# A change to a kernel

A Trainium2 kernel in raw Bass. Each change is traced through the code before it is run; then its result is given, and at the end why.

## The inputs

From the reference program:

~~~python
D_MODEL = 1024
BATCH = 1
SEQ = 512
DEPTH = 1
D_MIX = D_MODEL
D_A = D_MIX // 2
D_B = D_MIX - D_A
CHUNK = 128
H_A = 4
HD_A = D_A // H_A
H_B = 4
HD_B = D_B // H_B
CONV_W = 31
D_FF = 4 * D_MODEL
IN_COLS = 2 * D_A + 2 * D_B
EPS = 1e-6
HEAD_DIM = 64
DSA_HEADS = 8
DIFF_HEADS = 4
DIFF_DIM = 64
IDX_HEADS = 8
IDX_DIM = 64
TOPK_MAX = 256
D_FF_2 = 4 * D_MODEL
ROPE_THETA = 10000.0
Q_BLOCK = 128
NEG = -1e30
DSA_W = DSA_HEADS * HEAD_DIM
DIFF_W = DIFF_HEADS * 2 * DIFF_DIM
MIX_W = DSA_W + DIFF_W
IN_SIZES = (DSA_W, DSA_W, DSA_W,
            IDX_HEADS * IDX_DIM, IDX_DIM, IDX_HEADS,
            DIFF_W, DIFF_W, DIFF_W)
IN_COLS_2 = int(sum(IN_SIZES))
SPLIT_POINTS = tuple(int(v) for v in np.cumsum(IN_SIZES)[:-1])
f32 = jnp.float32
_drawn_inputs = setup_inputs
def setup_inputs(seed=0):
    out = dict(first_inputs(seed))
    for name, value in second_inputs(seed + 1).items():
        if name != "x":
            out[name + "_2"] = value
    return out
def setup_inputs(seed=0):
    import zlib
    import numpy as np
    out = dict(_drawn_inputs(seed))
    spreads = {}
    factors = {'sgu_ln_g': 9.54,
     'sgu_ln_b': 23.607,
     'conv_ln_b': 3.391,
     'g_post_mix_2': 3.989,
     'g_pre_mlp_2': 12.617,
     'g_post_mlp_2': 45.136,
     'g_diff_sub_2': 12.129,
     'lambda_q1_2': 43.528,
     'lambda_k1_2': 200.0,
     'lambda_q2_2': 2.781,
     'sgu_b': 3.059}
    for name, (base, spread) in spreads.items():
        noise = np.random.default_rng([zlib.crc32(name.encode()), seed]).standard_normal(out[name].shape)
        drawn = base * np.exp(spread * noise) if base else spread * noise
        out[name] = __import__('jax').numpy.asarray(drawn.astype(out[name].dtype))
    for name, factor in factors.items():
        out[name] = (out[name] * factor).astype(out[name].dtype)
    return out
~~~

## The kernel

This version passes the check below. Parts that the changes do not touch are left out, as marked.

~~~python
from contextlib import ExitStack
import math
import numpy as np
import concourse.bass as bass
from concourse import mybir
F32 = mybir.dt.float32
F32R = mybir.dt.float32r
ALU = mybir.AluOpType
ACT = mybir.ActivationFunctionType
P = 128
D = 1024
S = 512
KT = D // P
TB = S // P
FF = 4 * D
FT = FF // P
FH = FT // 2
TAPS = 31
PAD = TAPS - 1
POOL_TAPS = 10
HEADS = 8
HD = 64
# ... lines 23 to 25 left out
NEG = -1e30
TAKEN = -3e38
LAM_INIT = 0.8 - 0.6 * math.exp(0.0)
IDX_SCALE = (8 ** -0.5) * (64 ** -0.5)
# ... lines 30 to 35 stand in the diff
C_OUT1 = C_U + 4
C_FF1 = C_OUT1 + 8
C_IDXK = C_FF1 + 4 * FH
C_QI = C_IDXK + 1
# ... lines 40 to 43 left out
C_QK = C_VA + 4
C_OUT2 = C_QK + 8
C_FF2 = C_OUT2 + 8
CHUNKS = C_FF2 + 4 * FH
E_V, E_U, E_OUT1 = 8, 12, 16
E_FF1 = E_OUT1 + 16
E_P2 = E_FF1 + 2 * FH
# ... lines 51 to 56 left out
DIFF_TILES = DIFF_HEADS * TB
PAIRS = HEADS // 2
TILES = DIFF_TILES + PAIRS * TB
SPREAD_AT = {14: 0, 15: 1, 19: 2, 20: 3}
HIGH_AT = {16: 0, 17: 1, 19: 2, 20: 3}
# ... lines 62 to 67 stand in the diff
QK_EVICTED = (0, 0, 0, 1, 2, 3, 4, 6)
MOVES_AFTER = {C_QK + 10: 6, C_QK + 12: 7, C_QK + 13: 8, C_QK + 15: 9}
def part_at(n):
    if n < 10:
# ... lines 72 to 75 left out
def pieces_at(n):
    if n < min(PIECES):
        return range(0)
    first = sum(PIECES.get(m, 3) for m in range(min(PIECES), n))
    return range(first, first + PIECES.get(n, 3))
# ... lines 81 to 87 left out
def score_columns(n):
    tb = n % TB
    return slice(P, 3 * P) if tb == 1 else slice(0, (tb + 1) * P)
# ... lines 91 to 96 left out
for _name, _n in (("norm1", 8), ("norm2", 8), ("final", 8), ("pre_mix", 8), ("post_mix", 8),
                  ("pre_mlp", 8), ("conv_b", 4), ("conv_g", 4), ("conv_lb", 4),
                  ("diff_g", 1), ("sgu_g", 4), ("sgu_lb", 4), ("conv_w", 4 * TAPS)):
    COLS[_name] = _at
    _at += _n
# ... lines 102 to 107 stand in the diff
        place = [nc.sbuf_base + (-nc.sbuf_base) % 64]
        def size(shape):
            return 4 * int(np.prod(shape[1:]))
        def at(name, shape, dt, offset):
            return nc.alloc_sbuf_tensor_at(name, shape, dt, offset=offset)
        def sb(name, shape, dt=F32):
            offset = place[0]
            place[0] += size(shape) + (-size(shape)) % 32
            return at(name, shape, dt, offset)
        def sem(name):
            return ctx.enter_context(nc.semaphore(name))
        x = sb("x", [P, KT, S])
        xh_at = place[0]
        xh = sb("xh", [P, KT, S], F32R)
        xl_at = place[0]
# ... lines 123 to 128 stand in the diff
        ul_at = place[0]
        ul = sb("ul", [P, FH, S], F32R)
        ident = sb("ident", [P, P])
        ones = sb("ones", [P, P])
# ... lines 133 to 137 left out
        rb = sb("rb", [P, S])
        ss = sb("ss", [P, S])
        sq = [sb(f"sq{i}", [P, S]) for i in range(2)]
        sd = sb("sd", [P, 8])
        totals = sb("totals", [P, TB])
        row_squares = sb("row_squares", [P, 8])
        row_bias = sb("row_bias", [P, TB])
        row_factor = sb("row_factor", [P, 8])
# ... lines 146 to 152 stand in the diff
        mvs = sb("mvs", [P, TB, 8])
        stats = sb("stats", [P, TB, 8])
        max8 = sb("max8", [P, 3, 8])
        wnat = sb("wnat", [P, TB, 32])
# ... lines 157 to 160 left out
        nlam = sb("nlam", [P, 8])
        behind = place[0]
        half = FH // 2 * S * 4
        ug = at("ug", [P, 4, S], F32, uh_at + half)
# ... lines 165 to 170 left out
        rows = at("rows", [P, NROWS], F32, behind)
        mix_shift = at("mix_shift", [P, 4, P], F32, behind + 4 * NROWS)
        gpad = at("gpad", [P, 4, PAD + S], F32, behind + 7296)
        qi = at("qi", [P, 4, S], F32, uh_at)
        ka = at("ka", [P, 4, S], F32, uh_at)
        qd = at("qd", [P, 4, S], F32, uh_at + 8192)
        kd = at("kd", [P, 4, S], F32, uh_at + 16384)
        qa = at("qa", [P, 4, S], F32, uh_at + 24576)
        va = at("va", [P, TB, 512], F32, ul_at)
        vd = at("vd", [P, TB, 512], F32, ul_at + 8192)
        ropey = at("ropey", [P, 2, 2, S], F32, ul_at + 16384)
        probs4 = at("probs4", [P, 4, S], F32, ul_at + 24576)
        ym = at("ym", [P, KT, S], F32, uh_at + 8192)
        y0 = at("y0", [P, TB, 512], F32, behind)
        post = at("post", [P, D], F32, behind + 8192)
# ... lines 186 to 191 stand in the diff
        sinr = at("sinr", [P, S], F32, behind + 12288)
        probs5 = at("probs5", [P, S], F32, behind + 8192)
        probs6 = at("probs6", [P, S], F32, behind + 14336)
        probs = [probs4[:, i] for i in range(4)] + [probs5[:], probs6[:]]
        pT = [[tmp[3], vd[:, 0]], [tmb[2], vd[:, 1]]]
        turn_bank = [3, 0]
        relus = [sq[0], sq[1], tmb[2], tmp[3]]
        kept = [tmb[0], tmb[1], rb, vd[:, 2]]
        assert behind + 16384 <= nc.sbuf_usable_end, (behind + 16384, nc.sbuf_usable_end)
        bank = [ctx.enter_context(nc.psum_tensor(f"bank{i}", [P, S], F32)) for i in range(8)]
# ... lines 202 to 211 left out
        raw_loaded = [sem(f"raw_loaded{i}") for i in range(SLOTS)]
        high_ready, split_ready, chunk_done = sem("high_ready"), sem("split_ready"), sem("chunk_done")
# ... lines 214 to 216 left out
        sums_done, totals_ready, sd_ready, rn_ready, bc_done, bc_used = (
            sem("sums_done"), sem("totals_ready"), sem("sd_ready"), sem("rn_ready"), sem("bc_done"), sem("bc_used"))
        xh_ready, xl_ready, sq_ready, sq_added = sem("xh_ready"), sem("xl_ready"), sem("sq_ready"), sem("sq_added")
        xg_ready, x1_ready, part_done, conv_pool = sem("xg_ready"), sem("x1_ready"), sem("part_done"), sem("conv_pool")
        x1_kept, tap_ready, first_even_done = sem("x1_kept"), sem("tap_ready"), sem("first_even_done")
        evacuated, down_out = sem("evacuated"), sem("down_out")
        dve_chain = sem("dve_chain")
        sig_ready, glu_ready, conv_step = sem("sig_ready"), sem("glu_ready"), sem("conv_step")
        centered, cm_ready, head_sq, silu_ready = (
            sem("centered"), sem("cm_ready"), sem("head_sq"), sem("silu_ready"))
        u_ready, v_stats, v_std, v_factor, v_normed = (
            sem("u_ready"), sem("v_stats"), sem("v_std"), sem("v_factor"), sem("v_normed"))
        mix_sums, mix_shifts, mixed, mix_shifted, mix_used = (
            sem("mix_sums"), sem("mix_shifts"), sem("mixed"), sem("mix_shifted"), sem("mix_used"))
# ... lines 231 to 236 stand in the diff
        tables_scaled, rope_step, rope_ready = sem("tables_scaled"), sem("rope_step"), sem("rope_ready")
        rope_moved = [sem("rope_moved_even"), sem("rope_moved_odd")]
        ki_ready, ki_moved, wi_transposed, wnat_ready = (
            sem("ki_ready"), sem("ki_moved"), sem("wi_transposed"), sem("wnat_ready"))
        logit_done, relu_out, score_step, top_step = (
            sem("logit_done"), sem("relu_out"), sem("score_step"), sem("top_step"))
        scores_done, shifted, exp_done, probs_ready, turned, pT_ready, pv_done, o_kept = (
            sem("scores_done"), sem("shifted"), sem("exp_done"), sem("probs_ready"), sem("turned"),
            sem("pT_ready"), sem("pv_done"), sem("o_kept"))
        lam_exp, eps_scaled = sem("lam_exp"), sem("eps_scaled")
        ym_gained, y_scaled, x4_ready, x4_kept = (
            sem("ym_gained"), sem("y_scaled"), sem("x4_ready"), sem("x4_kept"))
        post_loaded, x4_turned, x4_moved, rows_done = (
            sem("post_loaded"), sem("x4_turned"), sem("x4_moved"), sem("rows_done"))
        first_squares, first_bias, first_gained, last_squares, last_root, last_factor, last_gained, first_scaled = (
# ... lines 252 to 257 stand in the diff
        @block.sync
        def _(sp):
            stream = a["wstream"]
            for k in range(KT):
                if k == 0:
                    sp.dma_start(raw[0][:, 0:512], stream[0][:, 0:512]).then_inc(half_loaded, 16)
                sp.dma_start(x[:, k], a["xT"][k]).then_inc(x_loaded[k], 16)
                if k == 3:
                    sp.dma_start(raw[0][:, 512:], stream[0][:, 512:]).then_inc(raw_loaded[0], 16)
                if k == 4:
                    sp.dma_start(raw[1][:], stream[1]).then_inc(raw_loaded[1], 16)
            for c in (2, 3):
                sp.dma_start(raw[c][:], stream[c]).then_inc(raw_loaded[c], 16)
            def load_rounds(first, last):
                with sp.Fori(first, last) as i:
                    for c in range(SLOTS):
                        sp.wait_ge(split_ready, i * SLOTS + (c - SLOTS + 1))
                        sp.dma_start(raw[c][:], stream[bass.ds(i * SLOTS + c, 1), :, :].rearrange("a p n -> (a p) n")
                                     ).then_inc(raw_loaded[c], 16)
            def load(n):
                sp.wait_ge(split_ready, n - SLOTS + 1)
                sp.dma_start(raw[n % SLOTS][:], stream[n]).then_inc(raw_loaded[n % SLOTS], 16)
            def move_rope(g, dst, m):
                sp.wait_ge(rope_ready, g + 1)
                if g == 7:
                    sp.wait_ge(logit_done, 24)
                for hh in range(4):
                    for part in range(2):
                        p0 = 64 * (hh % 2) + 32 * part
# ... lines 287 to 293 stand in the diff
                    g = MOVES_AFTER[n]
                    move_rope(g, (qa, ka)[g % 2], (g - 6) // 2)
            load_rounds(moving + 3, CHUNKS // SLOTS)
            for n in range(CHUNKS // SLOTS * SLOTS, CHUNKS):
                load(n)
            def store(t, d):
                ds = slice(512 * d, 512 * d + 512)
                sp.dma_start(a["out"][t][:, ds], x4rows[:, t, ds]).then_inc(stored, 16)
            for t in range(TB):
                sp.wait_ge(result, t + 1)
                store(t, 1)
                if t:
                    sp.wait_ge(pool_result, t)
# ... lines 307 to 311 left out
        def _(pool):
# ... lines 313 to 327 left out
            def high(c):
                nc.gpsimd.tensor_scalar(wh[c][:], raw[c][:], 1.0, 1.0, ALU.mult, ALU.mult).then_inc(high_ready, 1)
            def low(c):
                nc.gpsimd.tensor_tensor(wl[c][:], raw[c][:], wh[c][:].bitcast(F32), ALU.subtract
                                        ).then_inc(split_ready, 1)
# ... lines 333 to 354 left out
            def split_rounds(first, last):
                with pool.Fori(first, last) as i:
                    for c in range(SLOTS):
                        pool.wait_ge(raw_loaded[c], i * 16 + 16)
                        pool.wait_ge(chunk_done, i * SLOTS + (c - SLOTS + 1))
                        pool.sem_inc(slot_open, 1)
                        high(c)
                        pool.wait_ge(high_ready, i * SLOTS + (c + 1))
                        low(c)
# ... lines 364 to 382 left out
            def conv_taps(n):
                for t in range(pool_taps[0], pool_taps[0] + n):
                    src, w = gpad[:, 3, t:t + S], col("conv_w", 3 * TAPS + t)
# ... lines 386 to 396 left out
            def x4_squares():
# ... lines 398 to 400 left out
                for k in range(2, KT):
                    pool.wait_ge(sq_ready, done + k + 1)
                    pool.wait_ge(sq_added, done + k)
                    nc.gpsimd.tensor_tensor(ss[:], ss[:], sq[k % 2][:], ALU.add).then_inc(sq_added, 1)
# ... lines 405 to 408 left out
                           C_OUT1 + 3: (lambda: head_low(1), ),
                           C_OUT1 + 4: (lambda: conv_taps(POOL_TAPS - 8),),
                           C_OUT1 + 6: (lambda: head_low(2),)}
            for n in range(SLOTS, C_FF1):
# ... lines 413 to 420 stand in the diff
                    head_low2(0)
                    head_low2(1)
            split_rounds(last_round + 1, (C_FF2 + 3) // SLOTS)
            second_round = (C_FF2 + 3) // SLOTS
# ... lines 425 to 428 left out
            split_rounds(second_round + 1, CHUNKS // SLOTS)
# ... lines 430 to 436 left out
        def _(pe):
            mm = nc.tensor.matmul
            def three(out, wh_, wl_, mh, ml, start, stop):
                mm(out, wh_, mh, start=start, stop=False)
                mm(out, wh_, ml, start=False, stop=False)
                return mm(out, wl_, mh, start=False, stop=stop)
            def chunk_transposed(s, out, mh, ml, operand=None, tiles0=0, start=True, stop=True, hooks={},
                                 tokens=slice(0, S)):
                for k in range(8):
                    if operand is not None:
                        pe.wait_ge(operand[0], operand[1] + k + 1)
                    ks = slice(k * P, k * P + P)
                    last = three(out, wh[s][:, ks], wl[s][:, ks], mh[:, tiles0 + k, tokens], ml[:, tiles0 + k, tokens],
                                 start and k == 0, stop and k == 7)
                    if k in hooks:
                        hooks[k]()
                last.then_inc(chunk_done, 1)
# ... lines 454 to 473 left out
            def several(n0, banks, tiles0, between=None, evacuated_before=None, lag=0):
                for turn in range(8 + lag * (len(banks) - 1)):
                    for c, b in enumerate(banks):
# ... lines 477 to 480 left out
                        ks = slice(k * P, k * P + P)
# ... lines 482 to 516 left out
            def head_sums(h):
                at = 4 * (h % 2)
# ... lines 519 to 666 left out
            def feed_first(c0, e0, xl0, i, squares, together, between=None):
                several(c0, range(together), xl0, between, evacuated_before=e0 - 4)
                sums_at, spread_at = (0, 2) if i == 5 else (2, 4)
                norms = {sums_at: lambda: norm_sums(i, ss, 0, sq_added, squares),
                         spread_at: lambda: norm_spread(i)}
                for c in range(together, 4):
                    pe.wait_ge(split_ready, c0 + c + 1)
                    pe.wait_ge(evacuated, e0 + c - 3)
# ... lines 675 to 688 stand in the diff
                        pe.wait_ge(split_ready, dn0 + c + 1)
                        if kk == 0 and h:
                            pe.wait_ge(down_out, 8 * h + o - 1)
                        chunk_transposed((dn0 + c) % SLOTS, bank[4 + o][:], uh, ul, tiles0=8 * kk,
                                         operand=(ul_ready, ul0 + h * FH + 8 * kk) if o == 0 else None,
                                         start=kk == 0, stop=kk == 1)
                    with pe.Fori(1, 4) as r:
                        for c in range(4):
                            o, kk = divmod(c, 2)
                            pe.wait_ge(split_ready, r * 4 + (dn0 + c + 1))
                            if kk == 0:
                                pe.wait_ge(down_out, r * 2 + (8 * h + o - 1))
# ... lines 701 to 828 left out
            def project_part(c, k0, k1):
                out, slot = bank[QK_BANKS[c]], (C_QK + c) % SLOTS
# ... lines 831 to 833 left out
                for k in range(k0, k1):
                    ks = slice(k * P, k * P + P)
# ... lines 836 to 910 left out
            for h in range(2):
                up0 = C_FF2 + 2 * FH * h
# ... lines 913 to 924 left out
        def _(act):
# ... lines 926 to 1030 left out
            for k in range(KT):
                act.wait_ge(x1_ready, k + 1)
                A(xh[:, k], x1_bank[k % 4][:], ACT.Copy, scale=col("norm2", k)).then_inc(xh_ready, 1)
                A(x[:, k], x1_bank[k % 4][:], ACT.Copy).then_inc(x1_kept, 1)
                act.wait_ge(x1_kept, k + 1)
# ... lines 1036 to 1041 stand in the diff
                for h in range(2):
                    with act.Fori(0, FH // 4) as r:
                        for c in range(4):
                            act.wait_ge(evacuated, r * 4 + (e0 + h * FH + c + 1))
                            if u0 or h:
                                act.wait_ge(ul_ready, r * 4 + (u0 + h * FH + c - 3))
# ... lines 1048 to 1054 stand in the diff
                A(xh[:, k], x[:, k], ACT.Copy, scale=fgp[:, k:k + 1]).then_inc(xh_ready, 1)
                square(x[:, k])
                square(x[:, k], scale=col("final", k))
# ... lines 1058 to 1060 left out
            act.wait_ge(lam_dots, 2)
            A(nlam[:, 2:4], nlam[:, 0:2], ACT.Exp).then_inc(lam_exp, 1)
            act.wait_ge(tables_scaled, 2)
            norm_rb(6, rb)
            norm_rb(7, rb2)
            def move_rope(g, dst, m):
# ... lines 1067 to 1109 left out
            def exp(n):
                diff, h, tb = tile_of(n)
                N = (tb + 1) * P
                for e in range(2):
                    slot = 2 * (n % 3) + e
# ... lines 1115 to 1143 left out
            def step(n):
# ... lines 1145 to 1169 left out
                if n > DIFF_TILES + TB and n % TB == 1 or n == TILES:
                    pair = (n - DIFF_TILES - 1) // TB - (n != TILES)
# ... lines 1172 to 1230 left out
        def _(dve):
            V = nc.vector
            chain = [0]
            def link(ins):
                chain[0] += 1
                ins.then_inc(dve_chain, 1)
                dve.wait_ge(dve_chain, chain[0])
            def mul(out, p, q):
                return V.tensor_tensor(out, p, q, ALU.mult)
# ... lines 1240 to 1300 left out
            def conv(taps):
                for i in range(steps[0], steps[0] + taps):
                    j, t = DVE_TAPS[i]
                    first = t - (POOL_TAPS if j == 3 else 0)
# ... lines 1305 to 1308 left out
                    acc = conv_acc[i % 2][:]
                    src = gpad[:, j, t:t + S]
# ... lines 1311 to 1317 left out
                    else:
                        out = (conv_o if t % 2 else conv_a)[:, j % 2] if t >= TAPS - 2 else acc
                        ins = V.scalar_tensor_tensor(out=out, in0=src, scalar=w, in1=acc, op0=ALU.mult, op1=ALU.add)
# ... lines 1321 to 1497 left out
            def hidden(h, e0, u0, up0, b0=0):
                with dve.Fori(0, FH // 4) as r:
                    for c in range(4):
                        dve.wait_ge(chunk_done, r * 4 + (up0 + c + 1))
                        if u0 or h:
                            dve.wait_ge(uh_ready, r * 4 + (u0 + h * FH + c - 3))
                        V.scalar_tensor_tensor(out=tmp[c][:], in0=bank[b0 + c][:], scalar=0.0, in1=rb[:], op0=ALU.max,
                                               op1=ALU.mult).then_inc(evacuated, 1)
                        dve.wait_ge(uh_ready, r * 4 + (u0 + h * FH + c + 1))
# ... lines 1507 to 1530 stand in the diff
                    add_square(ss, True)
                    add_square(ss2, True)
# ... lines 1533 to 1542 stand in the diff
            link(mul(stats[:, 0, 0:4], rn[:, 0:4], NB[:, 4:8]))
            mul(rn[:, 4:8], stats[:, 0, 0:4], rn[:, 0:4]).then_inc(second_mean, 1)
            dve.wait_ge(sd_ready, 8)
            link(V.reciprocal(stats[:, 1, 0:4], sd[:, 4:8]))
            mul(rn1[:], stats[:, 1, 0:4], rn[:, 0:4]).then_inc(rn_ready, 2)
            dve.wait_ge(bc_done, 7)
            dve.wait_ge(tables_loaded, 32)
            mul(cosr[:], cosr[:], NB[:]).then_inc(tables_scaled, 1)
            mul(sinr[:], sinr[:], NB[:]).then_inc(tables_scaled, 1)
            dve.wait_ge(tables_scaled, 2)
            dve.wait_ge(lam_dots, 2)
            dve.wait_ge(chunk_done, C_IDXK + 1)
# ... lines 1555 to 1591 left out
            def index_scores(i0):
                for i in range(i0, i0 + 4):
# ... lines 1594 to 1600 left out
                    else:
                        dve.wait_ge(score_step, i)
                        ins = V.scalar_tensor_tensor(out=work[:, tb, 0:N], in0=relus[i % 4][:, 0:N], scalar=w,
# ... lines 1604 to 1652 left out
            def shift(n):
# ... lines 1654 to 1658 left out
                for e in range(2):
                    slot = 2 * (n % 3) + e
                    dve.wait_ge(scores_done, 2 * (n + (tb == 0)) + e + 1)
                    V.tensor_tensor_reduce(out=probs[slot][:, 0:N], in0=bank[4 + e][:, score_columns(n)], in1=m,
                                           scale=-ATT_SCALE, scalar=3e38, op0=ALU.add, op1=ALU.min,
                                           accum_out=soft[:, slot:slot + 1]).then_inc(shifted, 1)
            def normalise(n):
                diff, h, tb = tile_of(n)
                N = (tb + 1) * P
                slot = 2 * (n % 3)
# ... lines 1669 to 1689 left out
            def step(n):
# ... lines 1691 to 1718 left out
                if n > DIFF_TILES + TB and n % TB == 2:
                    pair = (n - DIFF_TILES) // TB - 1
# ... lines 1721 to 1818 left out
def kernel(**inputs):
# ... lines 1820 to 1825 left out
    def tiles(w, n):
# ... lines 1827 to 1843 left out
    at = np.cumsum([0, 512, 512, 512, 512, 64, 8, 512, 512, 512])
# ... lines 1845 to 1858 left out
    rows = [f["sgu_b"], f["lambda_q1_2"], f["lambda_k1_2"], f["lambda_q2_2"],
# ... lines 1860 to 1881 left out
~~~

## The check

Each version is built for the chip and then run in the instruction-level simulator with its race detector on. The run must end, and the outputs must be finite and agree with the reference within bounds. A version can fail by a data race, a semaphore race, a deadlock, NaN or inf, wrong values, a read of memory that it has not written, or a refusal by the build. The simulator fills memory that was never written with NaN and refuses most reads of bytes that still belong to an earlier tile. The race detector takes semaphore waits and drains, with what follows from them, as order. Queue order serves between TensorE's matmuls and transposes, except in the row-tile case below; on another engine it does not order a compute instruction's write after an earlier compute instruction's read, whatever the distance. It also counts as data races, when nothing orders them, two engines on one PSUM bank and 32-partition quadrant, reads included; two matmuls from different row tiles of one tiling mode into one bank and quadrant; and two Pool instructions in which different Q7 cores both read or both write the same 16 partitions, the cores being counted from each operand's start partition. A wait on an engine's compute instruction covers its earlier compute instructions. Most reads of SBUF or PSUM bytes last written under another tensor's name are refused, padding included.

## Change 1, to the kernel above

~~~diff
--- before.py
+++ after.py
@@ -30,6 +30,10 @@
 ATT_SCALE = 64 ** -0.5
 SLOTS = 4
 WARM_MIDDLE = 3
+Q = S // 2
+EARLY = slice(0, Q)
+LATE = slice(Q, S)
+PLAIN = 8
 C_GLU = 0
 C_V = C_GLU + 8
 C_U = C_V + 4
@@ -62,6 +66,7 @@
 LOW_AT = {20: 2, 21: 3}
 X3_FROM = 22
 PIECES = {20: 2, 21: 2, 24: 2, 27: 2, 30: 2, 31: 2, 32: 2}
+T_AFTER = (1, 2, 4, 5)
 OUT2_BANKS = (0, 6, 2, 3)
 X1_BANKS = (4, 5, 6, 3)
 QK_BANKS = (0, 1, 2, 0, 1, 2, 0, 2)
@@ -102,6 +107,18 @@
 NCOLS = _at
 ROW_BS, ROW_LAM = 0, S
 NROWS = S + 4 * HD
+def pair_runs():
+    return ((0, PLAIN), (FH // 2 - PLAIN // 2, 2 * FH))
+def pairs_of(h):
+    first, at = pair_runs()[h]
+    last = (FH // 2 - PLAIN // 2) if h == 0 else first + FH // 2
+    return range(first, last)
+def chunk_of(p):
+    first, at = pair_runs()[0 if p < FH // 2 - PLAIN // 2 else 1]
+    return C_FF1 + at + 2 * (p - first)
+def tile_pair(p):
+    f = chunk_of(p) - C_FF1
+    return f if f < FH else f - FH
 def build(nc, a):
     ctx = ExitStack()
     with ctx:
@@ -123,6 +140,7 @@
         xl = sb("xl", [P, KT, S], F32R)
         raw = [sb(f"raw{i}", [P, 1024]) for i in range(SLOTS)]
         wh = [sb(f"wh{i}", [P, 1024], F32R) for i in range(SLOTS)]
+        wl_at = place[0]
         wl = [sb(f"wl{i}", [P, 1024], F32R) for i in range(SLOTS)]
         uh_at = place[0]
         uh = sb("uh", [P, FH, S], F32R)
@@ -146,7 +164,9 @@
         rn = sb("rn", [P, 8])
         rn1 = sb("rn1", [P, TB])
         fgp = sb("fgp", [P, KT])
+        tmp_at = place[0]
         tmp = [sb(f"tmp{i}", [P, S]) for i in range(4)]
+        tmb_at = place[0]
         tmb = [sb(f"tmb{i}", [P, S]) for i in range(4)]
         ss2 = tmp[2]
         rb2 = ss
@@ -186,6 +206,13 @@
         x4b = at("x4b", [P, 4, TB, KT, 32], F32, xh_at)
         x4r = at("x4r", [P, TB, KT, 4, 32], F32, xl_at)
         x4rows = x4r[:].rearrange("p t k b j -> p t (k b j)")
+        pair_buffer3 = at("pair_buffer3", [P, S], F32, wl_at - 2048)
+        first_product = at("first_product", [P, Q], F32, wl_at + 3 * 4096 + 2048)
+        second_sum = at("second_sum", [P, Q], F32, wl_at + 3 * 4096 + 3072)
+        t_high = [at(f"t_high{i}", [P, 4, Q], F32R, o) for i, o in
+                  enumerate((behind, behind + 8192, tmb_at, tmp_at))]
+        t_low = [at(f"t_low{i}", [P, 4, Q], F32R, o + 4096) for i, o in
+                 enumerate((behind, behind + 8192, tmb_at, tmp_at))]
         work = at("work", [P, TB, S], F32, behind)
         ki = at("ki", [P, S], F32, behind + 8192)
         cosr = at("cosr", [P, S], F32, behind + 10240)
@@ -231,6 +258,11 @@
         mixa_high, mixa_low, mixb_high, mixb_low = (
             sem("mixa_high"), sem("mixa_low"), sem("mixb_high"), sem("mixb_low"))
         square_ready, uh_ready, ul_ready = sem("square_ready"), sem("uh_ready"), sem("ul_ready")
+        scaled_part, t_made, t_rounded, t_ready = (
+            sem("scaled_part"), sem("t_made"), sem("t_rounded"), sem("t_ready"))
+        sum_made, sum_rounded, sum_ready = sem("sum_made"), sem("sum_rounded"), sem("sum_ready")
+        product_done, product_kept, part_added = sem("product_done"), sem("product_kept"), sem("part_added")
+        raised = sem("raised")
         natural_done, even_out_done = sem("natural_done"), sem("even_out_done")
         gain_ready, second_mean, lam_dots, x3_ready = (
             sem("gain_ready"), sem("second_mean"), sem("lam_dots"), sem("x3_ready"))
@@ -252,6 +284,12 @@
             sem("first_squares"), sem("first_bias"), sem("first_gained"), sem("last_squares"), sem("last_root"),
             sem("last_factor"), sem("last_gained"), sem("first_scaled"))
         result, pool_result, stored = sem("result"), sem("pool_result"), sem("stored")
+        pair_buffers = [sq[0][:], sq[1][:], ss[:], pair_buffer3[:]]
+        def pair_buffer(p, i):
+            return pair_buffers[2 * (p % 2) + i]
+        def chunk_tile(p):
+            f = chunk_of(p) - C_FF1
+            return f if f < FH else f - FH
         def col(name, k, n=1):
             return cols[:, COLS[name] + k:COLS[name] + k + n]
         block = ctx.enter_context(nc.Block())
@@ -287,7 +325,14 @@
                         sp.dma_start(dst[p0:p0 + 32, 2 * m + hh // 2], ropey[32 * hh:32 * hh + 32, g % 2, part]
                                      ).then_inc(rope_moved[g % 2], 16)
             moving = (C_OUT2 - 1) // SLOTS
-            load_rounds(1, moving)
+            load_rounds(1, (C_FF1 + PLAIN + SLOTS) // SLOTS)
+            for h in range(2):
+                first, last = chunk_of(pairs_of(h)[0]), chunk_of(pairs_of(h)[-1]) + 2
+                for n in range(first + SLOTS, last + SLOTS):
+                    sp.wait_ge(sum_made, 4 * (pairs_of(h)[0] + (n - SLOTS - first) // 2 + 1))
+                    load(n)
+                following = C_FF1 + 2 * FH if h == 0 else moving * SLOTS
+                load_rounds((last + SLOTS) // SLOTS, (following + SLOTS) // SLOTS if h == 0 else moving)
             for n in range(moving * SLOTS, moving * SLOTS + 3 * SLOTS):
                 load(n)
                 if n in MOVES_AFTER:
@@ -413,8 +458,47 @@
                 split_chunk(n)
                 for job in after_chunk.get(n, ()):
                     job()
+            def split_pair(p):
+                n = chunk_of(p)
+                a, b = raw[n % SLOTS], raw[(n + 1) % SLOTS]
+                alone = p == pairs_of(0 if n < C_FF1 + FH else 1)[0]
+                pool.wait_ge(raw_loaded[n % SLOTS], 16 * (n // SLOTS + 1))
+                if alone:
+                    pool.wait_ge(chunk_done, n - 3)
+                else:
+                    pool.wait_ge(product_done, 6 * (p - 1) + 2)
+                nc.gpsimd.tensor_scalar(wh[0][:], a[:], 1.0, 1.0, ALU.mult, ALU.mult).then_inc(high_ready, 1)
+                pool.wait_ge(high_ready, n + 1)
+                nc.gpsimd.tensor_tensor(wl[0][:, 0:512], a[:, 0:512], wh[0][:, 0:512].bitcast(F32), ALU.subtract)
+                nc.gpsimd.tensor_tensor(wl[0][:, 512:], a[:, 512:], wh[0][:, 512:].bitcast(F32), ALU.subtract
+                                        ).then_inc(split_ready, 1)
+                pool.wait_ge(raw_loaded[(n + 1) % SLOTS], 16 * ((n + 1) // SLOTS + 1))
+                pool.wait_ge(chunk_done, n)
+                nc.gpsimd.tensor_scalar(wh[3][:, 0:512], b[:, 512:], 1.0, 1.0, ALU.mult, ALU.mult
+                                        ).then_inc(high_ready, 1)
+                pool.wait_ge(high_ready, n + 2)
+                nc.gpsimd.tensor_tensor(wl[3][:, 0:512], b[:, 512:], wh[3][:, 0:512].bitcast(F32), ALU.subtract
+                                        ).then_inc(split_ready, 1)
+            def split_behind(n0, p, tiles):
+                for c in range(SLOTS):
+                    n = n0 + c
+                    pool.wait_ge(raw_loaded[c], 16 * (n // SLOTS + 1))
+                    if c < 3:
+                        pool.wait_ge(product_done, 6 * p + 2 * c + 2)
+                    else:
+                        pool.wait_ge(chunk_done, n0)
+                        pool.wait_ge(ul_ready, tiles)
+                    high(c)
+                    pool.wait_ge(high_ready, n + 1)
+                    low(c)
             last_round = (C_OUT2 + 3) // SLOTS
-            split_rounds(C_FF1 // SLOTS, last_round)
+            split_rounds(C_FF1 // SLOTS, (C_FF1 + PLAIN) // SLOTS)
+            for h in range(2):
+                for p in pairs_of(h):
+                    split_pair(p)
+                n0 = C_FF1 + 2 * FH * h + FH
+                split_behind(n0, pairs_of(h)[-1], FH * (h + 1))
+                split_rounds(n0 // SLOTS + 1, n0 // SLOTS + FH // SLOTS if h == 0 else last_round)
             for n in range(last_round * SLOTS, last_round * SLOTS + SLOTS):
                 split_chunk(n)
                 if n == C_OUT2 + 3:
@@ -675,14 +759,63 @@
                     if c == 3 and i == 5:
                         pe.wait_ge(xl_ready, xl0 + KT)
                     chunk_transposed((c0 + c) % SLOTS, bank[c][:], xh, xl, hooks=norms if c == together else {})
+            def product(out, slot, part, mh, ml):
+                for k in range(4):
+                    ks = slice(512 * part + k * P, 512 * part + k * P + P)
+                    last = three(out, wh[slot][:, ks], wl[slot][:, ks], mh(k), ml(k), k == 0, k == 3)
+                return last
+            def pair(p, e, alone):
+                n = chunk_of(p)
+                out = [bank[(7 * (p - pairs_of(0 if n < C_FF1 + FH else 1)[0]) + i) % 5][:, EARLY] for i in range(7)]
+                pe.wait_ge(split_ready, n + 1)
+                if alone:
+                    pe.wait_ge(evacuated, e - 3)
+                else:
+                    pe.wait_ge(part_added, 5 * p - 3)
+                product(out[0], 0, 0, lambda k: xh[:, k, EARLY], lambda k: xl[:, k, EARLY]).then_inc(product_done, 1)
+                if alone:
+                    pe.wait_ge(evacuated, e - 2)
+                else:
+                    pe.wait_ge(part_added, 5 * p - 2)
+                product(out[1], 0, 1, lambda k: xh[:, 4 + k, EARLY], lambda k: xl[:, 4 + k, EARLY]
+                        ).then_inc(product_done, 1)
+                if p == 0:
+                    pe.wait_ge(t_ready, 16)
+                pe.wait_ge(sum_ready, 4 * p + 1)
+                if alone:
+                    pe.wait_ge(evacuated, e - 1)
+                else:
+                    pe.wait_ge(part_added, 5 * p)
+                product(out[2], 1, 1, lambda k: t_high[1][:, k], lambda k: t_low[1][:, k]).then_inc(product_done, 1)
+                pe.wait_ge(sum_ready, 4 * p + 2)
+                pe.wait_ge(evacuated, e if alone else e - 1)
+                product(out[3], 1, 0, lambda k: t_high[0][:, k], lambda k: t_low[0][:, k]).then_inc(product_done, 1)
+                pe.wait_ge(sum_ready, 4 * p + 3)
+                pe.wait_ge(evacuated, e)
+                if alone and p:
+                    pe.wait_ge(down_out, 8)
+                product(out[4], 2, 0, lambda k: t_high[2][:, k], lambda k: t_low[2][:, k]).then_inc(product_done, 1)
+                pe.wait_ge(sum_ready, 4 * p + 4)
+                pe.wait_ge(product_kept, p + 1)
+                product(out[5], 2, 1, lambda k: xh[:, 4 + k, LATE], lambda k: xl[:, 4 + k, LATE]
+                        ).then_inc(product_done, 1)
+                pe.wait_ge(split_ready, n + 2)
+                pe.wait_ge(part_added, 5 * p + 1)
+                product(out[6], 3, 0, lambda k: t_high[3][:, k], lambda k: t_low[3][:, k]).then_inc(chunk_done, 2)
             def feed_forward(c0, e0, ul0):
                 for h in range(2):
                     up0 = c0 + 2 * FH * h
-                    with pe.Fori(1 - h, FH // 4) as r:
-                        for c in range(4):
-                            pe.wait_ge(split_ready, r * 4 + (up0 + c + 1))
-                            pe.wait_ge(evacuated, r * 4 + (e0 + h * FH + c - 3))
-                            chunk_transposed((up0 + c) % SLOTS, bank[c][:], xh, xl)
+                    if h == 0:
+                        for c in range(4, PLAIN):
+                            pe.wait_ge(split_ready, up0 + c + 1)
+                            pe.wait_ge(evacuated, e0 + c - 3)
+                            chunk_transposed((up0 + c) % SLOTS, bank[c % 4][:], xh, xl)
+                    for p in pairs_of(h):
+                        pair(p, e0 + h * FH + tile_pair(p), p == pairs_of(h)[0])
+                    if h == 0:
+                        pe.wait_ge(part_added, 5 * pairs_of(h)[-1] + 3)
+                    else:
+                        pe.wait_ge(evacuated, e0 + 2 * FH - 1)
                     dn0 = up0 + FH
                     for c in range(4):
                         o, kk = divmod(c, 2)
@@ -1036,6 +1169,74 @@
                 square(x[:, k])
             norm_sd(5)
             norm_rb(5, rb)
+            def squared(f, src, out, previous=None):
+                A(uh[:, f % FH], src, ACT.Square).then_inc(uh_ready, 1)
+                if previous is not None:
+                    act.wait_ge(ul_ready, previous)
+                A(out, src, ACT.Square).then_inc(square_ready, 1)
+            def scaled_parts(k):
+                act.wait_ge(t_ready, 4 * k)
+                A(bank[4][:, EARLY], x[:, k, EARLY], ACT.Copy, scale=col("norm2", k)).then_inc(scaled_part, 1)
+                A(bank[5][:, EARLY], x[:, 4 + k, LATE], ACT.Copy, scale=col("norm2", 4 + k)).then_inc(scaled_part, 1)
+            def t_round(k):
+                for i, (t, src) in enumerate(((0, bank[4][:, EARLY]), (2, bank[5][:, EARLY]),
+                                              (1, bank[4][:, LATE]), (3, bank[5][:, LATE]))):
+                    act.wait_ge(t_made, 4 * k + (2 if i < 2 else i + 1))
+                    A(t_high[t][:, k], src, ACT.Copy).then_inc(t_rounded, 1)
+            def sum_round(p, i):
+                n = chunk_of(p)
+                alone = p == pairs_of(0 if n < C_FF1 + FH else 1)[0]
+                slot, part, made = ((1, 1, 2), (1, 0, 1), (2, 0, 4), (2, 1, 3))[i]
+                act.wait_ge(sum_made, 4 * p + made)
+                if alone:
+                    act.wait_ge(chunk_done, n - 3 + slot)
+                else:
+                    act.wait_ge(product_done, 6 * (p - 1) + 3 + i)
+                A(wh[slot][:, 512 * part:512 * part + 512], bank[7 - made % 2][:], ACT.Copy).then_inc(sum_rounded, 1)
+            def keep_product(p):
+                first = pairs_of(0 if p < FH // 2 - PLAIN // 2 else 1)[0]
+                act.wait_ge(product_done, 6 * p + 1)
+                if p > first:
+                    act.wait_ge(part_added, 5 * p - 3)
+                A(first_product[:], bank[7 * (p - first) % 5][:, EARLY], ACT.Copy).then_inc(product_kept, 1)
+            def raise_tile(p, i):
+                f = chunk_tile(p) + i
+                act.wait_ge(evacuated, E_FF1 + f + 1)
+                A(pair_buffer(p, i), pair_buffer(p, i), ACT.Relu).then_inc(raised, 1)
+                act.wait_ge(raised, 2 * p + i + 1)
+                A(uh[:, f % FH], pair_buffer(p, i), ACT.Square).then_inc(uh_ready, 1)
+            def square_tile(p, i):
+                f = chunk_tile(p) + i
+                act.wait_ge(ul_ready, f)
+                A(bank[5][:], pair_buffer(p, i), ACT.Square).then_inc(square_ready, 1)
+            for c in range(PLAIN):
+                act.wait_ge(evacuated, E_FF1 + c + 1)
+                A(uh[:, c], sq[c % 2][:], ACT.Square).then_inc(uh_ready, 1)
+                A(sq[c % 2][:], sq[c % 2][:], ACT.Square).then_inc(square_ready, 1)
+                if c in T_AFTER:
+                    scaled_parts(T_AFTER.index(c))
+                    t_round(T_AFTER.index(c))
+                if c == PLAIN - 2:
+                    for i in range(4):
+                        sum_round(0, i)
+            for h in range(2):
+                run = pairs_of(h)
+                if h:
+                    for i in range(4):
+                        sum_round(run[0], i)
+                    act.wait_ge(down_out, 8)
+                for p in run:
+                    keep_product(p)
+                    if p > run[0]:
+                        square_tile(p - 1, 1)
+                    if p < run[-1]:
+                        for i in range(4):
+                            sum_round(p + 1, i)
+                    raise_tile(p, 0)
+                    square_tile(p, 0)
+                    raise_tile(p, 1)
+                square_tile(run[-1], 1)
+            act.wait_ge(chunk_done, C_FF1 + 3 * FH)
             act.dma_start(cosr[:], a["cos"]).then_inc(tables_loaded, 16)
             act.dma_start(sinr[:], a["sin"]).then_inc(tables_loaded, 16)
             def hidden(e0, u0):
@@ -1048,7 +1249,6 @@
                             A(tmb[c][:], tmp[c][:], ACT.Square).then_inc(square_ready, 1)
                             A(uh[:, bass.ds(r * 4 + c, 1), :].rearrange("p a n -> p (a n)"), tmp[c][:], ACT.Square
                               ).then_inc(uh_ready, 1)
-            hidden(E_FF1, 0)
             act.wait_ge(gain_ready, 1)
             for k in range(KT):
                 act.wait_ge(down_out, 8 + k + 1)
@@ -1507,24 +1707,156 @@
                         V.tensor_tensor(ul[:, bass.ds(r * 4 + c, 1), :].rearrange("p a n -> p (a n)"), tmb[c][:],
                                         uh[:, bass.ds(r * 4 + c, 1), :].rearrange("p a n -> p (a n)").bitcast(F32),
                                         ALU.subtract).then_inc(ul_ready, 1)
-            def down_loop(dn0, acc):
-                with dve.Fori(0, 4) as r:
-                    for o in range(2):
-                        dve.wait_ge(chunk_done, r * 4 + (dn0 + 2 * o + 2))
-                        dst = acc[:, bass.ds(r * 2 + o, 1), :].rearrange("p a n -> p (a n)")
-                        V.tensor_tensor(dst, bank[4 + o][:], dst, ALU.add).then_inc(down_out, 1)
-            def down_tile(k, dn0, acc, done0):
-                dve.wait_ge(chunk_done, dn0 + 2 * k + 2)
-                dve.wait_ge(down_out, done0)
-                V.tensor_tensor(acc[:, k], bank[4 + k % 2][:], acc[:, k], ALU.add).then_inc(down_out, 1)
-            hidden(0, E_FF1, 0, C_FF1)
-            down_loop(C_FF1 + FH, x)
-            hidden(1, E_FF1, 0, C_FF1 + 2 * FH)
+            def lam_products():
+                link(mul(tmp[0][:, 0:HD], rows[:, ROW_LAM:ROW_LAM + HD], rows[:, ROW_LAM + HD:ROW_LAM + 2 * HD]))
+                V.reduce_sum(nlam[:, 0:1], tmp[0][:, 0:HD], mybir.AxisListType.X).then_inc(lam_dots, 1)
+                link(mul(tmp[1][:, 0:HD], rows[:, ROW_LAM + 2 * HD:ROW_LAM + 3 * HD], rows[:, ROW_LAM + 3 * HD:]))
+                V.reduce_sum(nlam[:, 1:2], tmp[1][:, 0:HD], mybir.AxisListType.X).then_inc(lam_dots, 1)
+                dve.wait_ge(lam_dots, 2)
+            def t_sums(k):
+                first, second = x[:, k], x[:, 4 + k]
+                g1, g2 = col("norm2", k), col("norm2", 4 + k)
+                t1, t2, t3, t4 = bank[4][:, EARLY], bank[4][:, LATE], bank[5][:, EARLY], bank[5][:, LATE]
+                def scaled_less(out, src, gain, other):
+                    V.scalar_tensor_tensor(out=out, in0=src, scalar=gain, in1=other, op0=ALU.mult, op1=ALU.subtract
+                                           ).then_inc(t_made, 1)
+                def t_rest(t, src, rounded):
+                    dve.wait_ge(t_rounded, 4 * k + rounded)
+                    V.tensor_tensor(t_low[t][:, k], src, t_high[t][:, k].bitcast(F32), ALU.subtract
+                                    ).then_inc(t_ready, 1)
+                dve.wait_ge(scaled_part, 2 * k + 2)
+                scaled_less(t1, first[:, LATE], g1, t1)
+                scaled_less(t3, first[:, LATE], g1, t3)
+                dve.wait_ge(t_made, 4 * k + 2)
+                t_rest(0, t1, 1)
+                scaled_less(t2, second[:, LATE], g2, t1)
+                t_rest(2, t3, 2)
+                dve.wait_ge(t_made, 4 * k + 3)
+                t_rest(1, t2, 3)
+                scaled_less(t4, second[:, EARLY], g2, t2)
+                dve.wait_ge(t_made, 4 * k + 4)
+                t_rest(3, t4, 4)
+            def raws(p):
+                n = chunk_of(p)
+                return raw[n % SLOTS], raw[(n + 1) % SLOTS]
+            def weight_sums_first(p):
+                ra, rbw = raws(p)
+                n = chunk_of(p)
+                for m in (n, n + 1):
+                    dve.wait_ge(raw_loaded[m % SLOTS], 16 * (m // SLOTS + 1))
+                if p:
+                    dve.wait_ge(sum_ready, 4 * p)
+                V.tensor_tensor(bank[6][:], rbw[:, 0:512], rbw[:, 512:], ALU.add).then_inc(sum_made, 1)
+                dve.wait_ge(sum_made, 4 * p + 1)
+                V.tensor_tensor(bank[7][:], bank[6][:], ra[:, 0:512], ALU.subtract).then_inc(sum_made, 1)
+            def weight_sums_last(p):
+                ra, rbw = raws(p)
+                dve.wait_ge(sum_ready, 4 * p + 2)
+                V.tensor_tensor(bank[6][:], ra[:, 512:], bank[7][:], ALU.subtract).then_inc(sum_made, 1)
+                V.tensor_tensor(bank[7][:], bank[7][:], rbw[:, 512:], ALU.subtract).then_inc(sum_made, 1)
+            def weight_rest(p, i):
+                slot, part, made = ((1, 1, 2), (1, 0, 1), (2, 0, 4), (2, 1, 3))[i]
+                at = slice(512 * part, 512 * part + 512)
+                dve.wait_ge(sum_made, 4 * p + made)
+                dve.wait_ge(sum_rounded, 4 * p + i + 1)
+                V.tensor_tensor(wl[slot][:, at], bank[7 - made % 2][:], wh[slot][:, at].bitcast(F32), ALU.subtract
+                                ).then_inc(sum_ready, 1)
+            def product_bank(p, i):
+                first = pairs_of(0 if p < FH // 2 - PLAIN // 2 else 1)[0]
+                return bank[(7 * (p - first) + i) % 5][:, EARLY]
+            def first_corner(p):
+                dve.wait_ge(product_done, 6 * p + 2)
+                dve.wait_ge(product_kept, p + 1)
+                V.tensor_tensor(pair_buffer(p, 0)[:, EARLY], product_bank(p, 1), first_product[:], ALU.add
+                                ).then_inc(part_added, 1)
+            def second_product(p):
+                dve.wait_ge(product_done, 6 * p + 3)
+                V.tensor_tensor(second_sum[:], product_bank(p, 2), first_product[:], ALU.add).then_inc(part_added, 1)
+            def fifth_product(p):
+                dve.wait_ge(product_done, 6 * p + 4)
+                dve.wait_ge(part_added, 5 * p + 2)
+                V.tensor_tensor(pair_buffer(p, 0)[:, LATE], product_bank(p, 3), second_sum[:], ALU.add
+                                ).then_inc(part_added, 1)
+            def seventh_product(p):
+                dve.wait_ge(product_done, 6 * p + 5)
+                V.tensor_tensor(pair_buffer(p, 1)[:, EARLY], product_bank(p, 4), second_sum[:], ALU.add
+                                ).then_inc(part_added, 1)
+                dve.wait_ge(part_added, 5 * p + 3)
+                V.tensor_tensor(pair_buffer(p, 1)[:, LATE], product_bank(p, 4), pair_buffer(p, 0)[:, LATE], ALU.add
+                                ).then_inc(part_added, 1)
+            def third_product(p):
+                dve.wait_ge(product_done, 6 * p + 6)
+                dve.wait_ge(part_added, 5 * p + 5)
+                out = pair_buffer(p, 0)[:, LATE]
+                V.tensor_tensor(out, product_bank(p, 5), out, ALU.add).then_inc(evacuated, 1)
+            def fourth_product(p):
+                dve.wait_ge(chunk_done, chunk_of(p) + 2)
+                dve.wait_ge(part_added, 5 * p + 4)
+                out = pair_buffer(p, 1)[:, EARLY]
+                V.tensor_tensor(out, product_bank(p, 6), out, ALU.add).then_inc(evacuated, 1)
+            def rest_of_tile(f, src):
+                dve.wait_ge(square_ready, f + 1)
+                V.tensor_tensor(ul[:, f % FH], src, uh[:, f % FH].bitcast(F32), ALU.subtract).then_inc(ul_ready, 1)
+            def scaled_down(k, n0, done0):
+                dve.wait_ge(chunk_done, n0 + 2 * k + 2)
+                link(mul(bank[4 + k % 2][:], bank[4 + k % 2][:], rb[:]))
+                V.tensor_tensor(x[:, k], bank[4 + k % 2][:], x[:, k], ALU.add).then_inc(down_out, 1)
+            lam_products()
+            link(mul(rb[:], rb[:], rb[:]))
+            for c in range(PLAIN):
+                dve.wait_ge(chunk_done, C_FF1 + c + 1)
+                V.tensor_scalar(sq[c % 2][:], bank[c % 4][:], 0.0, None, ALU.max).then_inc(evacuated, 1)
+                rest_of_tile(c, sq[c % 2][:])
+                if c in T_AFTER:
+                    t_sums(T_AFTER.index(c))
+                if c == PLAIN - 2:
+                    weight_sums_first(0)
+                    weight_rest(0, 0)
+                    weight_rest(0, 1)
+                    weight_sums_last(0)
+                    weight_rest(0, 2)
+                    weight_rest(0, 3)
+            def pair_run(run):
+                for p in run:
+                    following = p < run[-1]
+                    first_corner(p)
+                    if following:
+                        weight_sums_first(p + 1)
+                    second_product(p)
+                    if p > run[0]:
+                        rest_of_tile(chunk_tile(p - 1) + 1, bank[5][:])
+                    fifth_product(p)
+                    if following:
+                        weight_rest(p + 1, 0)
+                        weight_rest(p + 1, 1)
+                    seventh_product(p)
+                    if following:
+                        weight_sums_last(p + 1)
+                    third_product(p)
+                    if following:
+                        weight_rest(p + 1, 2)
+                    fourth_product(p)
+                    if following:
+                        weight_rest(p + 1, 3)
+                    rest_of_tile(chunk_tile(p), bank[5][:])
+                rest_of_tile(chunk_tile(run[-1]) + 1, bank[5][:])
+            pair_run(pairs_of(0))
+            second = pairs_of(1)[0]
+            for k in range(KT):
+                scaled_down(k, C_FF1 + FH, 0)
+                if k == KT - 2:
+                    weight_sums_first(second)
+                    weight_rest(second, 0)
+                    weight_rest(second, 1)
+                    weight_sums_last(second)
+                    weight_rest(second, 2)
+                    weight_rest(second, 3)
+            pair_run(pairs_of(1))
             link(V.tensor_scalar(diff_gain[:], col("diff_g", 0), 1.0 - LAM_INIT, None, ALU.mult))
             mul(fgp[:], col("final", 0, 8), col("pre_mix", 0, 8)).then_inc(gain_ready, 1)
             dve.wait_ge(gain_ready, 1)
             for k in range(KT):
-                down_tile(k, C_FF1 + 3 * FH, x, 8)
+                scaled_down(k, C_FF1 + 3 * FH, 8)
                 low_part(k, x[:, k], fgp[:, k:k + 1])
                 if k == 0:
                     dve.wait_ge(uh_ready, 2 * FH)
@@ -1533,10 +1865,6 @@
                 else:
                     add_square(ss, False)
                     add_square(ss2, False)
-            link(mul(tmp[0][:, 0:HD], rows[:, ROW_LAM:ROW_LAM + HD], rows[:, ROW_LAM + HD:ROW_LAM + 2 * HD]))
-            V.reduce_sum(nlam[:, 0:1], tmp[0][:, 0:HD], mybir.AxisListType.X).then_inc(lam_dots, 1)
-            link(mul(tmp[1][:, 0:HD], rows[:, ROW_LAM + 2 * HD:ROW_LAM + 3 * HD], rows[:, ROW_LAM + 3 * HD:]))
-            V.reduce_sum(nlam[:, 1:2], tmp[1][:, 0:HD], mybir.AxisListType.X).then_inc(lam_dots, 1)
             dve.wait_ge(sd_ready, 7)
             dve.wait_ge(bc_done, 6)
             link(V.reciprocal(rn[:, 0:4], sd[:, 0:4]))
~~~

### Trace

1. Hunks in order.
- Constants: `Q`, `EARLY`, `LATE`, `PLAIN = 8`, `T_AFTER`; helpers `pair_runs`, `pairs_of`, `chunk_of`, `tile_pair`.
- SBUF views: `pair_buffer3` over the end of `wh[3]`; `first_product` and `second_sum` over the second half of `wl[3]`; `t_high`/`t_low` over `behind`, `tmb` and `tmp`.
- New semaphores, among them `t_made`, `sum_made`, `product_done`, `part_added` and `raised`.
- SP: loads for the paired chunks wait on `sum_made`.
- Pool: `split_pair` and `split_behind` replace rounds.
- PE: seven products per pair of chunks, in banks 0 to 4.
- ACT: the first `hidden` goes. Rounding, squaring and `raise_tile` come in, on `sq`, `ss`, banks 4 to 7 and `uh`. The table DMAs move later.
- DVE: `hidden`, `down_loop` and `down_tile` calls are replaced by sums in banks 4 to 7, pair sums and `scaled_down`. The lambda products move earlier.

2. Chunk arithmetic. `FH` is 16. `pair_runs()` is `((0, 8), (4, 32))`, so `pairs_of(0)` is 0..3 and `pairs_of(1)` is 4..11. `chunk_of(0)` is C_FF1+8, `chunk_of(3)` is C_FF1+14, `chunk_of(4)` is C_FF1+32 and `chunk_of(11)` is C_FF1+46. `tile_pair` gives 8..14, then 16..30. Eight plain tiles and 2·12 paired tiles make 32, which agrees with the `evacuated` range.

3. SBUF spans. `t_high[i]` is 4·256·4 = 4096 bytes and `t_low[i]` the same, so each pair fills 8192. `tmp` and `tmb` are 8192 each. At `behind` the pairs end at 16384, the bound already asserted. `pair_buffer3` takes bytes 2048..4096 of `wh[3]`; the pair split writes only `wh[3][:, 0:512]`. `first_product` and `second_sum` take bytes 2048..4096 of `wl[3]`, and `split_pair` writes only its first 2048. The overlays do not collide inside a run.

4. Does `t_high[0]` destroy `rows` before the lambda products read them? `lam_products()` now comes first on DVE and ends with `dve.wait_ge(lam_dots, 2)`. ACT writes `t_high[0]` only after `t_made`, which DVE raises later. Closed by that wait.

5. The removed `hidden` multiplied by `rb` before squaring. Now `relu` is squared unscaled and `scaled_down` multiplies by `rb` squared, from `link(mul(rb[:], rb[:], rb[:]))`. Relu commutes with a positive factor, so the algebra holds. The DVE wait for ACT's `rb` is in lines left out; `hidden` itself had none, so nothing is concluded from it.

6. Banks 4 and 5 in `t_sums`, k = 0. ACT writes both and `scaled_part` reaches 2. DVE makes t1 and t3, `t_made` 2. ACT reads bank 4, then bank 5. DVE touches bank 4 after `t_rounded` 1 and bank 5 after 2. ACT reads bank 4 LATE after `t_made` 3, and that wait covers the earlier `t_rest(0, ...)` read. The read of bank 5 LATE waits for 4. The next k waits for `t_ready` 4. Two engines never share a bank unordered here.

7. Products. Pair p uses `(7 * (p - first) + i) % 5`, banks 0,1,2,3,4,0,1 for the first pair and 2,3,4,0,1,2,3 for the next. The sixth product of the first pair reuses bank 0, read by `keep_product`, and waits `product_kept` p+1. The seventh reuses bank 1, read by `first_corner`, and waits `part_added` 5p+1. Product 0 of the next pair takes bank 2, read by `second_product`, behind 5(p+1)−3 = 5p+2. These reuses are ordered.

8. The combination on DVE. `seventh_product` reads `pair_buffer(p, 0)[:, LATE]` as an input, and `third_product` then writes it in place. Is that write ordered after that read? `dve.wait_ge(part_added, 5 * p + 5)` waits for the reader itself, not merely for the 5p+3 that made the data. This write after read is closed by a semaphore.

9. The same question for `weight_sums_last`. For p = 0 the lines are `dve.wait_ge(sum_ready, 4 * p + 2)`, then `V.tensor_tensor(bank[6][:], ra[:, 512:], bank[7][:], ALU.subtract).then_inc(sum_made, 1)`, then `V.tensor_tensor(bank[7][:], bank[7][:], rbw[:, 512:], ALU.subtract).then_inc(sum_made, 1)`. The first reads bank 7 and raises `sum_made` to 3. The second overwrites all of bank 7. No wait on `sum_made` 3 and no drain stands between them, and `V` is plainly `nc.vector`. Both are Vector instructions, and the check does not take Vector queue order for a write after an earlier read. The Trainium skill's VectorE page likewise warns that the DRAIN after each Vector op is no visibility fence for a same-engine dependence. The two accesses to bank 7 are unordered. This recurs for every p, 0 to 11.

10. The plain loop on ACT, c = 0. After `act.wait_ge(evacuated, E_FF1 + c + 1)` come `A(uh[:, c], sq[c % 2][:], ACT.Square).then_inc(uh_ready, 1)` and `A(sq[c % 2][:], sq[c % 2][:], ACT.Square).then_inc(square_ready, 1)`. The first reads `sq[0]`; the second writes `sq[0]`. No printed line waits for `uh_ready` between them, though the definition of `A` is left out. The removed `hidden` squared `tmp[c]` into `tmb[c]`, another buffer, so this pattern is new at this place. It has the same shape as step 9 and comes earlier in time, at the first plain chunk.

11. Could a transitive order save either place? In step 10, DVE waits for `square_ready`, which lies after both. In step 9, ACT's `sum_round` waits for `made` 4 and 3, also after or independent of the writer's start. Neither puts an edge between reader and writer. The DVE overwrite of `sq[c % 2]` two chunks later is ordered: ACT waits for the evacuation of c−1, which covers DVE's earlier `rest_of_tile`, and DVE then waits for `square_ready`.

12. Remaining places. `raise_tile` waits for `raised` between the in-place Relu and the Square that reads it; the next Square goes to bank 5, not in place. `square_tile` waits `ul_ready` f before rewriting bank 5, so DVE's read of the previous tile is done. The `cosr` and `sinr` loads lie over `t_high[1]`/`t_low[1]` and wait for `chunk_done` C_FF1+3·FH, after the last pair's products. Each added DVE instruction has at most one PSUM tensor input. `seventh_product` and `scaled_down` also mix PSUM with SBUF. No deadlock shows in the first trips.

13. Weighing. The unguarded overwrites of `sq[c % 2]` on ACT and of `bank[7]` on DVE lie on every schedule, with no branch around them. The values would probably still come out right, so the race detector is what should object. The `sq` case would be met first, and the `bank[7]` case rests on printed lines alone. The forecast is a data race.

Verdict before the run: it fails with a data race (chance of passing: 21 in 100).

### Result

The version deadlocked.

~~~text
DeadlockException: Deadlock detected!
simulate(): machine quiescent with 44 timeline(s) still parked — deadlock:
  core 0 I-280: parked on SemWait { wait: SyncWait { sync_type: semaphore, id: 175, ant_name: Some("sum_made"), wait_mode: sem_ge_imm, wait_value: Some(24), wait_reg: None }, receive_overhead_ns: 0 }
  core 0 I-2957: parked on SemWait { wait: SyncWait { sync_type: semaphore, id: 144, ant_name: Some("evacuated"), wait_mode: sem_ge_imm, wait_value: Some(61), wait_reg: None }, receive_overhead_ns: 29 }
~~~

## Trying a fix

The `evacuated` wait for 61 is PE's, in `pair(4, ...)`. `chunk_of(4)` is C_FF1+32, so `tile_pair(4)` is 32−16 = 16, a tile number that already counts the first half. The changed call adds `h * FH` again: e = 32+16+16 = 64, and `pe.wait_ge(evacuated, e - 3)` asks for 61. The first half leaves only 48, and pair 4 raises it further only after its products. DVE therefore stays in `first_corner(4)` and never makes pair 5's sums. SP, loading `first + 6`, waits for `sum_made` 4·(4+1+1) = 24. The repair must supply e = 48 for pair 4. Dropping the term at the call does so; `tile_pair` itself gives the right tile numbers. `chunk_tile` users on ACT add only `E_FF1`, so no other printed place double-counts.

~~~diff
--- before.py
+++ after.py
@@ -812,5 +812,5 @@
                             chunk_transposed((up0 + c) % SLOTS, bank[c % 4][:], xh, xl)
                     for p in pairs_of(h):
-                        pair(p, e0 + h * FH + tile_pair(p), p == pairs_of(h)[0])
+                        pair(p, e0 + tile_pair(p), p == pairs_of(h)[0])
                     if h == 0:
                         pe.wait_ge(part_added, 5 * pairs_of(h)[-1] + 3)
~~~

Pair 4 then waits for 45 to 48, all reached in the first half, and pair 5 for 49 and 50, which pair 4 supplies. The last pair's e is 62, and evacuation ends at 64. The first half keeps its values. Bank reuse stays guarded: the first down products already waited for `ul_ready` 16. The risk is a fault hidden in the second half, or a report on the in-place overwrites of steps 9 and 10, which the run passed without one. Chance of passing: 83 in 100.

The patched version passed the check.

The run confirms that dropping `h * FH` ends the deadlock, and that the rest of the change passes with it, in the simulator only, since the patched version was not run on a chip. The patch cures the fault, gives up nothing of the change and adds no order. The calls of `feed_forward` are left out, so taking its `e0` as `E_FF1` and `ul0` as 0 was an inference; the number 61 bears out the first.

## Why change 1 failed

A wait for at least a count can end only if increments that do not themselves depend on that wait having passed can reach it; this follows from how the code's semaphores work. Before the change, `r * 4 + (e0 + h * FH + c - 3)` needed `h * FH`, because `r` and `c` count within one half. A chip would hang too (not run): the Trainium skill's hang guide lists unsatisfiable semaphore waits as a cause.

The trace in hindsight. Step 2 had the deciding number, "16..30", but never put it into `e0 + h * FH + tile_pair(p)`. Step 7 checked bank reuse only through `part_added` and `product_kept`, and step 12's "No deadlock shows in the first trips" left the second half unrun. At p = 11 the sum is 32 + 16 + 30 = 78, above the phase's final 64.

Steps 9 and 10 were false as forecasts. The patched version keeps the `bank[7]` overwrite and the `sq[c % 2]` square unchanged, and the check accepted both; the printed text shows nothing that orders them. Step 13's forecast of a data race rested on these two places and was false with them. Step 9 also stretched the VectorE page: its measured warning concerns a same-engine read after a write, not a write after a read. The simulator's pass does not settle either place for a chip.

To carry over. When a loop over two halves passes a semaphore base plus an index helper, work out the wait value at the first and last trip of the second half, and compare it with the increments already possible there; a helper may already count the first half.
